# A change to a kernel

A Trainium2 kernel in Tile. Each change is traced through the code before it is run; then its result is given, and at the end why.

## The inputs

From the reference program:

~~~python
D_MODEL = 1024
BATCH = 1
SEQ = 256
DEPTH = 2
GRID_W = 64
CTX_LEN = 256
ROPE_THETA = 10000.0
NORM_EPS = 1e-6
LB_FLOOR = 1e-30
Q_BLOCK = 128
CHUNK = 64
DA_HEADS = 4
DA_QK_DIM = 64
DA_V_DIM = 2 * DA_QK_DIM
HG_HEADS = 4
HG_K_DIM = 64
HG_V_DIM = 64
GD_HEADS = 4
GD_K_DIM = 64
GD_V_DIM = 64
GD_CONV = 3
FFN_CONV = 3
D_FF = 2816
DA_QK_W = DA_HEADS * 2 * DA_QK_DIM
DA_V_W = DA_HEADS * DA_V_DIM
HG_K_W = HG_HEADS * HG_K_DIM
HG_V_W = HG_HEADS * HG_V_DIM
GD_K_W = GD_HEADS * GD_K_DIM
GD_V_W = GD_HEADS * GD_V_DIM
MIX_W = DA_V_W + HG_V_W + GD_V_W
IN_SPLIT = (DA_QK_W, DA_QK_W, DA_V_W, HG_K_W, HG_V_W, 2 * HG_K_W, HG_V_W,
            2 * GD_K_W + GD_V_W, 2 * GD_HEADS, 2 * GD_HEADS, GD_V_W)
IN_COLS = sum(IN_SPLIT)
F32 = jnp.float32
kernel_name = "hybrid_diffattn_hgrn2_gdn_convffn_dit"
_drawn_inputs = setup_inputs
def setup_inputs(seed: int = 0) -> dict:
    key = jax.random.key(seed)
    ks = jax.random.split(key, 24)
    def nrm(k, shape, s):
        return jax.random.normal(k, shape, F32) * s
    dt = jnp.exp(jax.random.uniform(ks[15], (DEPTH, 2, GD_HEADS), F32, math.log(1e-3), math.log(1e-1)))
    return {
        'x': nrm(ks[0], (BATCH, SEQ, D_MODEL), 1.0),
        'c': nrm(ks[1], (BATCH, D_MODEL), 1.0),
        'ctx': nrm(ks[2], (BATCH, CTX_LEN, D_MODEL), 1.0),
        'c_ctx': nrm(ks[3], (D_MODEL,), 1.0),
        'ada_w': nrm(ks[4], (DEPTH, D_MODEL, 6 * D_MODEL), 0.5 * D_MODEL ** -0.5),
        'ada_b': nrm(ks[5], (DEPTH, 6 * D_MODEL), 0.01),
        'norm_g': 1.0 + nrm(ks[6], (DEPTH, 4, D_MODEL), 0.02),
        'w_in': nrm(ks[7], (DEPTH, D_MODEL, IN_COLS), D_MODEL ** -0.5),
        'w_out': nrm(ks[8], (DEPTH, MIX_W, D_MODEL), MIX_W ** -0.5),
        'da_lambda': nrm(ks[9], (DEPTH, 4, DA_QK_DIM), 0.1),
        'da_subln_g': 1.0 + nrm(ks[10], (DEPTH, DA_V_DIM), 0.02),
        'hg_lb_logits': nrm(ks[11], (DEPTH, 2, HG_K_W), 0.1),
        'hg_norm_g': 1.0 + nrm(ks[12], (DEPTH, HG_V_DIM), 0.02),
        'gd_conv_w': nrm(ks[13], (DEPTH, GD_CONV, 2 * GD_K_W + GD_V_W), GD_CONV ** -0.5),
        'gd_a_log': jnp.log(jax.random.uniform(ks[14], (DEPTH, 2, GD_HEADS), F32, 1.0, 16.0)),
        'gd_dt_bias': dt + jnp.log(-jnp.expm1(-dt)),
        'gd_norm_g': 1.0 + nrm(ks[16], (DEPTH, GD_V_DIM), 0.02),
        'ffn_w_up': nrm(ks[17], (DEPTH, D_MODEL, 2 * D_FF), D_MODEL ** -0.5),
        'ffn_conv_w': nrm(ks[18], (DEPTH, FFN_CONV, 2 * D_FF), FFN_CONV ** -0.5),
        'ffn_conv_b': nrm(ks[19], (DEPTH, 2 * D_FF), 0.01),
        'ffn_w_down': nrm(ks[20], (DEPTH, D_FF, D_MODEL), D_FF ** -0.5),
    }
def setup_inputs(seed=0):
    import zlib
    import numpy as np
    out = dict(_drawn_inputs(seed))
    spreads = {}
    factors = {'norm_g': 2.873,
     'da_lambda': 4.228,
     'da_subln_g': 8.0,
     'hg_lb_logits': 8.0,
     'hg_norm_g': 8.0,
     'gd_norm_g': 8.0,
     'ffn_conv_b': 8.0}
    for name, (base, spread) in spreads.items():
        noise = np.random.default_rng([zlib.crc32(name.encode()), seed]).standard_normal(out[name].shape)
        drawn = base * np.exp(spread * noise) if base else spread * noise
        out[name] = jnp.asarray(drawn.astype(out[name].dtype))
    for name, factor in factors.items():
        out[name] = (out[name] * factor).astype(out[name].dtype)
    return out
~~~

## The kernel

This version passes the check below. Parts that the changes do not touch are left out, as marked.

~~~python
import itertools
import math
from contextlib import ExitStack
import numpy as np
import concourse.bacc as bacc
import concourse.bass as bass
import concourse.tile as tile
from concourse import mybir
from concourse.bass_utils import run_bass_kernel_spmd
F32 = mybir.dt.float32
F32R = mybir.dt.float32r
U32 = mybir.dt.uint32
# ... lines 13 to 15 left out
PSUM = bass.MemoryType.PSUM
P = 128
D = 1024
KT = 8
DEPTH = 2
NCTX = 256
NTOK = 512
# ... lines 23 to 30 left out
R2, RAW, WHI, WLO = 16, 4, 3, 2
W = ("raw", "whi", "wlo")
SPLIT = 4
BANKS = 'dh'
EDGE = (
    dict(mul=1, add=2, norm=4, lo=1, acc=1, dy=0, dx=0, wlo=2, nxt=0, fill=2, rate=5, hold=0),
    dict(mul=4, add=0, norm=3, lo=1, acc=1, dy=1, dx=0, wlo=2, nxt=0, fill=2, rate=36, hold=0),
    dict(mul=3, add=0, norm=3, lo=1, acc=0, dy=1, dx=8, wlo=2, nxt=2, fill=2, rate=5, hold=1),
    dict(mul=3, add=0, norm=3, lo=1, acc=0, dy=1, dx=0, wlo=2, nxt=0, fill=2, rate=5, hold=0),
)
RATE = ((103, 222, 32, 70, 10, 20), (90, 192, 89, 122, 3, 8))
# ... lines 42 to 45 left out
def in_columns():
# ... lines 47 to 55 left out
    for h2 in range(2):
        for kind in (ga, gb):
            for d in range(2):
                for hp in range(2):
                    ab.append(kind + d * 4 + hp * 2 + h2)
# ... lines 61 to 63 left out
for _name, _w in (("g", 32), ("adab", 48), ("subln", 1), ("lbl", 4), ("hgn", 1), ("gdn", 1),
# ... lines 65 to 70 left out
for _name, _w in (("ident", 128), ("ones", 128), ("sel", 2), ("sel8", 16), ("eps", 1), ("one", 1), ("bones", 128),
                  ("perm", 128), ("i64", 64), ("inc2", 128), ("ninc2", 128), ("pstr2", 128),
                  ("hgm", 6 * 64), ("cos", 256), ("sin", 256)):
# ... lines 74 to 76 left out
C_EARLY = C_OFF["bones"][0]
def constants():
# ... lines 79 to 83 left out
    put("ident", np.eye(P))
    put("ones", 1.0)
    same = (i[:, None] // 64) == (i[None] // 64)
    put("bones", same)
# ... lines 88 to 102 left out
    hg = []
    for lev in range(LEVELS):
        b = 1 << lev
        sib = (r // (2 * b)) == (j // (2 * b))
        rl, jl = (r // b) % 2 == 0, (j // b) % 2 == 0
        hg.append(sib & (rl != jl))
    put("hgm", np.concatenate(hg, 1))
    n_freq = 16
    freq = np.float32(10000.0) ** (-np.arange(n_freq, dtype=np.float32) / np.float32(n_freq))
# ... lines 112 to 115 left out
    put("eps", EPS)
    put("one", 1.0)
    put("sel", i[:, None] % 32 == np.arange(2)[None])
    put("sel8", i[:, None] % 16 == np.arange(16)[None])
    return c
TABLES = {"le": "natural_log_exp_and_others", "silu": "silu_and_others", "sig": "sigmoid_and_others"}
def order_of(d):
    return list(range(8)) if d == 0 else [3, 2, 1, 0, 7, 6, 5, 4]
class Kernel:
    def __init__(self, ctx, tc, I, out, dbg=None):
        self.tc, self.nc, self.I, self.out, self.dbg = tc, tc.nc, I, out, dbg
        self.table, self.table_ins, self.members, self.prev_members = None, None, [], []
        E = ctx.enter_context
# ... lines 129 to 143 stand in the diff
        t = self.pg(tag, name)
        return [t[:, :512], t[:, 512:]]
    def small(self, tag, w, bufs=2):
        return self.pool.tile([P, w], F32, tag=f"s{tag}", bufs=bufs, name=self.nm("s" + tag))
    def bank(self, p, name):
        return self.ps[p].tile([P, 512], F32, tag="b", name=self.nm(name))
    def dump(self, name, ap):
        if self.dbg is not None and name in self.dbg:
            self.nc.sync.dma_start(self.dbg[name], ap)
    def _dep(self, ins, names):
        x = getattr(ins, "ins", ins)
        for n in names:
            self.tc.add_manual_dep(
                x, n, mybir.DependencyInfo(mybir.DependencyClass.NoSync, mybir.DependencyReason.DATA), reason="table order")
        return x.name
    def tables(self, want):
# ... lines 160 to 162 left out
        names = list(self.members)
        if self.table_ins is not None:
            names.append(self.table_ins)
# ... lines 166 to 168 left out
    def act(self, out, in_, func, scale=1.0, bias=None, accum_out=None):
        want = {AF.Exp: "le", AF.Ln: "le", AF.Silu: "silu", AF.Sigmoid: "sig"}.get(func)
        kw = {}
        if bias is not None:
            kw["bias"] = bias
        if accum_out is not None:
            kw["accum_out"] = accum_out
        if want is not None:
            self.tables(want)
        ins = self.nc.scalar.activation(out, in_, func, scale=scale, **kw)
        if want is not None:
            self.members.append(self._dep(ins, [self.table_ins]))
# ... lines 181 to 193 left out
    def load_x(self, ly):
        self.x = []
        for k in range(KT):
            t = self.tmp("r2", "x")
            if ly == 0:
                self.nc.sync.dma_start(t, self.I["xT"][:, k, :])
            else:
                self.nc.sync.dma_start(t[:, NCTX:], self.xs[:, k, :])
            self.x.append(t)
    def C(self, name, a=0, b=None):
        o, w = C_OFF[name]
        return self.c[:, o + a:o + (w if b is None else b)]
    def V(self, ly, name, a=0, b=None):
        o, w = V_OFF[name]
        return self.v[ly][:, o + a:o + (w if b is None else b)]
    def load_raw(self, src, cols, tag="raw"):
        raw = self.pg(tag, "raw")
        self.nc.sync.dma_start(raw[:, :cols], src)
        return raw
    def wload(self, src, kg=8, m=128, pool=0, tags=W):
        nc = self.nc
        cols = kg * m
        raw = self.load_raw(src, cols, tags[0])
        hi = self.pg(tags[1], "whi", F32R)
        lo = self.pg(tags[2], "wlo", F32R)
        nc.scalar.copy(hi[:, :cols], raw[:, :cols])
        cut = (kg - pool) * m
        for e, a, b in ((nc.gpsimd, cut, cols), (nc.vector, 0, cut)):
            if a < b:
                e.tensor_sub(lo[:, a:b], raw[:, a:b], hi[:, a:b].bitcast(F32))
        view = lambda t: t[:, :cols].rearrange("p (k m) -> p k m", m=m)
        return view(hi), view(lo)
    def dense(self, ps, w, acts, lo, hi, order=None, first=True, last=True):
        nc = self.nc
        wh, wl = w
        ks = list(order or range(len(acts)))
        for k in ks:
            ah, al = acts[k][:, 0, lo:hi], acts[k][:, 1, lo:hi]
            nc.tensor.matmul(ps, wh[:, k, :], ah, start=first and k == ks[0], stop=False)
            nc.tensor.matmul(ps, wl[:, k, :], ah, start=False, stop=False)
            nc.tensor.matmul(ps, wh[:, k, :], al, start=False, stop=last and k == ks[-1])
# ... lines 235 to 245 left out
    def split_act(self, page, src, lo, hi, eng="v"):
# ... lines 247 to 251 left out
    def ada(self, ly, blocks, tags=("raw",), bank="d"):
        nc = self.nc
        mod = self.mod[ly]
# ... lines 255 to 267 left out
                nc.tensor.transpose(ps2[:, 128 * i:128 * i + 128], st[:, i * 128:(i + 1) * 128], self.C("ident"))
# ... lines 269 to 273 left out
    def ada_unit(self, u):
        nc = self.nc
        mod = self.mod[0]
        ps = self.bank("g", "ada")
# ... lines 278 to 315 left out
    def sumsq_mm(self, acc, src, a, b, last):
        if "ps" not in acc:
            acc["ps"] = self.bank("a", "ss")
            first = True
        else:
            first = False
        self.nc.tensor.matmul(acc["ps"][:, a:b], self.C("ones"), src[:, a:b], start=first, stop=last)
# ... lines 323 to 355 left out
    def norm_mod(self, ly, which, pages, k, r, a, b, e, A=None):
# ... lines 357 to 359 left out
        for s, c, d in self.streams(a):
            if c < b:
                B = self.ada_col(ly, 0 if which == 0 else 3, k, s)
                hi, lo = pages[k][:, 0, c:d], pages[k][:, 1, c:d]
# ... lines 364 to 369 left out
                    (nc.gpsimd if e["lo"] else nc.vector).tensor_sub(lo, t[:, c:d], hi.bitcast(F32))
# ... lines 371 to 397 left out
    def conv3(self, dst, ps, w3, bias):
# ... lines 399 to 405 left out
        pv = ps.rearrange("p (s t) -> p s t", s=n)
# ... lines 407 to 410 left out
        ps = self.bank("d", "in")
# ... lines 412 to 419 left out
    def proj_part(self, ly, idx, hT, a, b, dst, pool=0):
        w = self.wload(self.I["w_in"][ly, idx], 8, 128, pool or (EDGE[1]["nxt"] if b - a == 256 else 0))
        ps = self.bank("d", "in")
# ... lines 423 to 428 left out
    def head_end(self, o, gcol, gate, inv_n, ones, lo, p, tag, mtag):
        nc = self.nc
        sq = self.tmp(tag, "fsq")
        ps2 = self.bank(p, "fin")
        page = self.act_page(mtag, "mix")
        for s, a, b in self.streams(lo):
            nc.scalar.activation(sq[:, a:b], o[:, a:b], AF.Square)
            nc.tensor.matmul(ps2[:, a:b], ones, sq[:, a:b], start=True, stop=True)
        for s, a, b in self.streams(lo):
            self.act(sq[:, a:b], ps2[:, a:b], AF.Ln, scale=inv_n, bias=self.C("eps"))
            self.act(sq[:, a:b], sq[:, a:b], AF.Exp, scale=-0.5)
            nc.vector.scalar_tensor_tensor(o[:, a:b], o[:, a:b], gcol, sq[:, a:b], ALU.mult, ALU.mult)
            if gate is not None:
                nc.vector.tensor_mul(o[:, a:b], o[:, a:b], gate[:, a:b])
            self.split_act(page, o[:, a:b], a, b, "g")
        return page
    def bmm(self, pv, L, R, items):
        for n, c in enumerate(items):
            l, r = L(c), R(c)
            for h in (0, 64):
                self.nc.tensor.matmul(pv[h:h + 64, n], l[h:h + 64], r[h:h + 64], start=True, stop=True)
    def relay(self, p, dst, srcs):
        nc = self.nc
        ps = self.bank(p, "rel")
        n = 0
        for t, a, b in srcs:
            for c in range(a, b, 128):
                nc.tensor.transpose(ps[:, 128 * n:128 * n + 128], t[:, c:c + 128], self.C("ident"))
                n += 1
        pv = ps.rearrange("p (n e) -> p n e", e=128)
        dv = dst.rearrange("p (n two e) -> p n two e", two=2, e=64)
        for h in range(2):
            for q in range(2):
                o, i = dv[64 * h:64 * h + 64, :, q, :], pv[64 * q:64 * q + 64, :, 64 * h:64 * h + 64]
                if h == q:
                    nc.scalar.copy(o, i)
                else:
                    nc.vector.tensor_copy(o, i)
    def gdn_gates(self, ly, ab):
        nc = self.nc
        ps = self.bank("g", "abt")
        pv = ps[:, 0:64].rearrange("p (c j) -> p c j", j=8)
# ... lines 471 to 477 left out
        for hp in range(2):
            for d in range(2):
                j = d * 2 + hp
                src = lambda j: pv[:, :, j].rearrange("p (hf c) -> p hf c", hf=2)
# ... lines 482 to 495 left out
        for hp in range(2):
# ... lines 497 to 499 left out
        ps = self.bank("g", "gc")
        pg = ps[:, 0:64]
        lv = la.rearrange("p (q s c) -> p q s c", s=2, c=4)
        for s in range(2):
            po = pg[:, 16 * s:16 * s + 16].rearrange("p (q c) -> p q c", c=4)
            for h in (0, 64):
                nc.tensor.matmul(po[h:h + 64], self.C("inc2", 64 * s, 64 * s + 64)[h:h + 64], lv[h:h + 64, :, s, :], start=True, stop=True)
        nc.tensor.matmul(pg[:, 32:64], self.C("bones"), la, start=True, stop=True)
        gc = self.small("gc", 32)
        nc.vector.tensor_copy(gc.rearrange("p (q s c) -> p s q c", s=2, c=4), pg[:, 0:32].rearrange("p (s q c) -> p s q c", s=2, c=4))
        kd = self.small("kd", 32)
# ... lines 511 to 517 left out
    def gdn(self, ly, hp, G, kq, v, last, res):
# ... lines 519 to 522 left out
        hgm = self.C("hgm").rearrange("p (l t) -> p l t", t=64)
# ... lines 524 to 527 left out
            nc.tensor.matmul(ps[:, l:], self.C("bones"), sq[:, l:], start=True, stop=True)
# ... lines 529 to 533 left out
        for hf in range(2):
# ... lines 535 to 539 left out
            two = lambda ap: ap.unsqueeze(1).to_broadcast([P, 2, 4, 64])
# ... lines 541 to 546 left out
            nc.tensor.matmul(pb, self.C("bones"), E1, start=True, stop=True)
# ... lines 548 to 585 left out
            for lev in range(LEVELS):
                b = 1 << lev
                def joint(c0, c1, bit0):
                    ap = MT[:, 256 * bit0 + 64 * c0:256 * bit0 + 64 * c0 + 1]
                    return bass.AP(tensor=ap.tensor, offset=ap.offset,
                                   ap=[list(ap.ap[0]), [2 * b, (c1 - c0) * 32 // b], [b + (256 if bit0 == 0 else -256), 2], [1, b]])
                nb = lambda t: t.rearrange("p (n two b) -> p n two b", two=2, b=b)
                rt = self.tmp("g2", "rt")[:, 0:256]
                if lev:
                    ps = self.bank("g", "rt")
                    self.bmm(ck(ps), lambda c: Nv[:, c, :], lambda c: joint(c, c + 1, 0), range(4))
                    src = ps[:, 0:256]
                else:
                    src = mtx
# ... lines 600 to 608 left out
                ps2 = self.bank("g", "dT")
                self.bmm(ck(ps2), lambda c: ck(Mx)[:, c, :], lambda c: ck(rt)[:, c, :], range(4))
                nc.vector.tensor_tensor(joint(0, 4, 0), joint(0, 4, 0), nb(ps2[:, 0:256]), ALU.subtract)
                yield
            pF = self.pg("g", "gF")
            kt, R, U, Sst = pF[:, 0:512], pF[:, 512:1024], X, pC[:, 512:1024]
            def scaled(dst, src, n):
                nc.gpsimd.tensor_tensor(s4(dst), two(src), sel(n).rearrange("p (s c) -> p s c", s=2).unsqueeze(3).to_broadcast([P, 2, 4, 64]), ALU.mult)
            scaled(R, vtok, "beta")
            scaled(kt, ktok, "kd")
            yield
            rv, uv, kv, sv = ck(R), ck(U), ck(kt), ck(Sst)
            def pair(t, i):
                ap = t[:, 64 * (3 - i):64 * (3 - i) + 1]
                return bass.AP(tensor=ap.tensor, offset=ap.offset, ap=[list(ap.ap[0]), [64 + 128 * i, 2], [1, 64]])
            if carry is not None:
                nc.vector.tensor_copy(pair(Sst, 0), ck(carry))
            for i in range(4):
                js = (3 - i, 4 + i)
                if hf or i:
                    ps = self.bank("g", "ks")
                    pv = ck(ps)
                    self.bmm(pv, lambda j: kc[:, j % 4, :], lambda j: sv[:, j, :], js)
                    for s in range(2):
                        j = js[s]
                        nc.vector.scalar_tensor_tensor(rv[:, j, :], pv[:, s, :], sel("nbe")[:, j:j + 1], rv[:, j, :], ALU.mult, ALU.add)
                    yield
                ps = self.bank("g", "vn")
                self.bmm(ck(ps), lambda j: MTv[:, j, :], lambda j: rv[:, j, :], js)
                nc.scalar.copy(pair(U, i), ck(ps[:, 0:128]))
# ... lines 639 to 641 left out
                ps2 = self.bank("g", "kv")
                p2 = ck(ps2)
                self.bmm(p2, lambda j: kv[:, j, :], lambda j: uv[:, j, :], js)
                if i == 3:
                    carry = self.small("Scar", 128, 1)
                dst = pair(Sst, i + 1) if i < 3 else ck(carry)
                if hf == 0 and i == 0:
                    nc.vector.tensor_copy(dst, p2[:, 0:2])
                else:
                    for s in range(2):
                        nc.vector.scalar_tensor_tensor(dst[:, s], sv[:, js[s], :], gl[:, js[s]:js[s] + 1], p2[:, s, :], ALU.mult, ALU.add)
# ... lines 653 to 655 left out
            po = self.bank("g", "go")
            pv = ck(po)
            for c in range(4):
                items = []
                for s in (1, 0):
                    j = 4 * s + c
                    items.append((uv[:, j, :], SC[:, j, :]))
                    if hf or (c if s == 1 else 3 - c):
                        items.append((sv[:, j, :], qe[:, j, :]))
                for n, (l, r) in enumerate(items):
                    for h in (0, 64):
                        nc.tensor.matmul(pv[h:h + 64, c, :], l[h:h + 64], r[h:h + 64], start=n == 0, stop=n == len(items) - 1)
            if o is None:
                o = self.tmp("r2", "go")
                res[hp] = o
            nc.scalar.copy(o[:, 256 * hf:256 * hf + 256], po[:, 0:256])
            yield
    def hgrn_lb(self):
        nc = self.nc
        l = [self.V(i, "lbl") for i in range(DEPTH)]
# ... lines 676 to 685 left out
        self.lbs = []
        for ly in range(DEPTH):
            lb = self.cp.tile([P, 4], F32, name=f"lb{ly}")
            om = self.cp.tile([P, 4], F32, name=f"om{ly}")
            fl = self.cp.tile([P, 4], F32, name=f"fl{ly}")
            if ly == 0:
                nc.vector.tensor_sub(lb, e0, e0)
            else:
                nc.vector.tensor_add(lb, e0, e1)
                nc.vector.tensor_sub(lb, lb, e0)
            nc.vector.tensor_scalar(om, lb, -1.0, 1.0, ALU.mult, ALU.add)
            nc.vector.tensor_scalar(fl, lb, 1e-30, None, ALU.max)
            self.lbs.append((om, fl))
# ... lines 699 to 806 stand in the diff
        lt = self.tmp("d2", "lam")
        nc.sync.dma_start(lt[:, :256], self.I["lam"][ly])
        l = lt[:, :256].rearrange("p (a b d) -> p a b d", a=2, b=2)
        pr = lt[:, 256:384].rearrange("p (a d) -> p a d", a=2)
        nc.vector.tensor_tensor(pr, l[:, :, 0, :], l[:, :, 1, :], ALU.mult)
        s = self.small("ls", 2)
        nc.vector.reduce_sum(s, pr, axis=AX.X)
        self.act(s, s, AF.Exp)
        nl = self.cp.tile([P, 1], F32, name=f"nlam{ly}")
        nc.vector.tensor_sub(nl, s[:, 1:2], s[:, 0:1])
        nc.vector.tensor_scalar(nl, nl, -lam_init, None, ALU.add)
        gs = self.cp.tile([P, 1], F32, name=f"subg{ly}")
        nc.vector.tensor_scalar(gs, self.V(ly, "subln"), 1.0 - lam_init, None, ALU.mult)
        return nl, gs
    def da_values(self, dv):
        ps = self.bank("a", "vt")
        for tt in range(4):
            self.nc.tensor.transpose(ps[:, 128 * tt:128 * tt + 128], dv[:, 128 * tt:128 * tt + 128], self.C("ident"))
        vt = self.tmp("vt", "vt")
        self.nc.scalar.copy(vt, ps)
        return vt
    def rope(self, t):
        nc = self.nc
        t = t[:, NCTX:]
        ps = self.bank("a", "rope")
        nc.tensor.matmul(ps[:, :256], self.C("perm"), t, start=True, stop=True)
        r = self.tmp("d2", "rope")[:, :256]
        nc.vector.tensor_tensor(r, ps[:, :256], self.C("sin"), ALU.mult)
        nc.vector.tensor_tensor(t, t, self.C("cos"), ALU.mult)
        nc.vector.tensor_tensor(t, t, r, ALU.add)
    def da(self, ly, h, q, k, vt, nl, gs, last, res):
        nc = self.nc
        lo = NCTX if last else 0
        o = self.tmp("r2", "do")
        for s, a, b in self.streams(lo):
            nk = 2 if s == 0 else 4
            wts = []
            for qt in range(2):
                e, rc = [], []
                for m in range(2):
                    ps = self.bank("a", "sc")
# ... lines 848 to 851 left out
                    nc.vector.tensor_scalar(mx, mx, -0.125, None, ALU.mult)
                    em = self.tmp("d2", "em")[:, :128 * nk]
# ... lines 854 to 856 left out
                    e.append(em)
                    rc.append(sm)
                nc.vector.tensor_tensor(rc[1], rc[1], nl, ALU.mult)
                nc.vector.tensor_scalar(e[0], e[0], rc[0], None, ALU.mult)
                nc.vector.scalar_tensor_tensor(e[0], e[1], rc[1], e[0], ALU.mult, ALU.add)
                yield
                pt = self.bank("a", "wt")
                for kk in range(nk):
                    nc.tensor.transpose(pt[:, 128 * kk:128 * kk + 128], e[0][:, 128 * kk:128 * kk + 128], self.C("ident"))
                wt = self.tmp("r2", "wt")
                nc.scalar.copy(wt[:, :128 * nk], pt[:, :128 * nk])
                wts.append(wt)
                yield
            po = self.bank("a", "do")
            for qt in range(2):
                for kk in range(nk):
                    nc.tensor.matmul(po[:, 128 * qt:128 * qt + 128], vt[:, 128 * kk:128 * kk + 128], wts[qt][:, 128 * kk:128 * kk + 128],
                                     start=kk == 0, stop=kk == nk - 1)
            nc.scalar.copy(o[:, a:b], po[:, :256])
            yield
        res[h] = self.head_end(o, gs, None, 1.0 / 128, self.C("ones"), lo, "a", "r2", "qk")
        yield
    def weave(self, *lists, until=None, fill=0):
        gens = [[g, n, 0.0] for g, n in lists]
        stop = lists[until][0] if until is not None else None
        if fill and self.fill is not None:
            gens.append([self.fill, fill, 0.0])
        while any(x[0] is not self.fill for x in gens):
            x = min(gens, key=lambda x: x[2])
# ... lines 886 to 888 left out
            except StopIteration:
                gens.remove(x)
                if x[0] is self.fill:
                    self.fill = None
                if x[0] is stop:
                    return
    def drain(self):
        if self.fill is not None:
            self.weave((self.fill, 1))
            self.fill = None
    def mixers(self, ly, hT, last, pending):
        nc = self.nc
        rate = RATE[ly]
        qlo = NCTX if last else 0
        ab = self.tmp("r2", "ab")
        kq = [self.pg("kq", "kq").rearrange("p (s t) -> p s t", s=2) for hp in range(2)]
        gv = [self.tmp("r2", "gv") for hp in range(2)]
        gg, hg, hq = [[None] * 2 for i in range(3)]
        hf = [None] * 4
        R = {}
        tiles = []
        for hp in range(2):
            tiles += [(GD_K + hp, kq[hp][:, 0, :]), (GD_Q + hp, kq[hp][:, 1, :]), (GD_V + hp, gv[hp])]
        late = [(base + i, (l, i)) for base, l, n in ((HG_F, hf, 4), (HG_Q, hq, 2), (HG_G, hg, 2), (GD_G, gg, 2)) for i in range(n)]
        def part(idx, dst, a, b, pool=0):
            if a >= qlo or idx // 2 not in (GD_Q // 2, GD_G // 2, HG_Q // 2, HG_G // 2):
                if isinstance(dst, tuple):
                    l, i = dst
                    if l[i] is None:
                        l[i] = self.tmp("r2", "raw")
                    dst = l[i]
                yield from self.proj_part(ly, idx, hT, a, b, dst, pool)
        def finish(idx, dst, ps, a, b):
            if idx < GD_G:
                self.conv3(dst[:, a:b], ps[:, a:b], [self.V(ly, "cw", 3 * idx + j, 3 * idx + j + 1) for j in range(3)], None)
            else:
                self.evac(idx, dst[:, a:b], ps[:, a:b])
        def ab_proj(a, b):
            raw = self.load_raw(self.I["w_ab"][ly], 128).rearrange("p (k j) -> p k j", j=16)[:, 0:KT]
            w = self.pg("g", "wab", F32R)[:, :256].rearrange("p (k s j) -> p k s j", s=2, j=16)
            nc.scalar.copy(w[:, :, 0, :], raw)
            nc.vector.tensor_sub(w[:, :, 1, :], raw, w[:, :, 0, :].bitcast(F32))
            ps = self.bank("g", "ab")
# ... lines 932 to 935 left out
            nc.scalar.copy(ab[0:32, a:b], ps[0:32, a:b])
        def head(a, b, more):
            ab_proj(a, b)
            yield
            for n, (idx, dst) in enumerate(tiles + more):
                yield from part(idx, dst, a, b)
        def first():
            todo = list(zip(tiles, "ddaahh"))
            tags = [("raw", "qk", "fk")] * 4 + [("raw", "qk", "whi"), ("raw", "whi", "wlo")]
            run = []
            for v in range(KT + AHEAD):
                if v < KT:
                    pending.ada(v)
                    for (idx, dst), p in todo[TPU * v:TPU * v + TPU]:
                        w = self.wload(self.I["w_in"][ly, idx], tags=tags[len(run)])
                        run.append([idx, dst, self.bank(p, "in"), w, 0])
# ... lines 952 to 954 left out
                for x in run if u > 0 else ():
                    idx, dst, ps, w, done = x
                    self.dense(ps, w, hT, 0, NTOK, range(done, u), first=done == 0, last=u == KT)
                    x[4] = u
            ab_proj(0, NTOK)
            for idx, dst, ps, w, _ in run:
                finish(idx, dst, ps, 0, NTOK)
            yield
        def tail():
            for n, (idx, dst) in enumerate(late):
                yield from part(idx, dst, NCTX if last and n < 4 else qlo if n >= 4 else 0, NTOK, 8 if n < TPOOL and not last else 0)
        if last:
            self.weave((head(0, NCTX, late[:4]), EDGE[1]["rate"]), (pending, 16))
            self.weave((head(NCTX, NTOK, []), 1))
        else:
            self.weave((first(), 1))
        for idx, dst in tiles:
            l = qlo if idx // 2 == GD_Q // 2 else 0
            self.act(dst[:, l:], dst[:, l:], AF.Silu)
        G = self.gdn_gates(ly, ab)
        nl, gs = self.da_lambda(ly)
        mix = {}
        def gd():
            for hp in range(2):
                go = {}
                yield from self.gdn(ly, hp, G, kq[hp], gv[hp], last, go)
                mix[6 + hp] = self.head_end(go[hp], self.V(ly, "gdn"), gg[hp], 1.0 / 64, self.C("bones"), qlo, "g", "r2", "g")
                yield
        gd = gd()
        self.weave((tail(), 30), (gd, rate[5]), until=0)
        for t in hq + hg + gg:
            self.act(t[:, qlo:], t[:, qlo:], AF.Silu)
        FK = self.hgrn_gates(ly, hf)
        vts = {}
        def in_proj():
            seq = [("hi", HG_I, i, 0) for i in range(2)]
            for i in range(4):
                seq += [("dk", DA_K, i, 0), ("dv", DA_V, i, 0), ("dq", DA_Q, i, qlo)]
            for n, base, i, lo in seq:
                if n == "dk":
                    page = self.pg("qk", "qk")
                t = {"dk": lambda: page[:, :512], "dq": lambda: page[:, 512:]}.get(n, lambda: self.tmp("r2", "raw"))()
                yield from self.proj_copy(ly, base + i, hT, lo, t)
                if n in ("dk", "dq"):
                    self.rope(t)
# ... lines 1000 to 1016 stand in the diff
        return [mix[i] for i in range(8)]
    def ada_gen(self, blocks, bank="d", tags=("raw",)):
        for ly, j in blocks:
            self.ada(ly, [j], tags, bank)
            yield
    def out_proj(self, ly, mix, ss, a, b):
        for m in range(KT):
            e = EDGE[2 * ly]
            w = self.wload(self.I["w_out"][ly, m], pool=e["wlo"])
            ps = self.bank(BANKS[m % 2] if a and not ly else "d", "op")
            self.dense(ps[:, a:b], w, mix, a, b, ORDER)
            self.nc.scalar.activation(self.ys[m][:, a:b], ps[:, a:b], AF.Copy, scale=self.ada_gate(ly, 0)[:, m, a // 256:a // 256 + 1])
            self.sumsq_add(ss, "hv", m, ps[:, a:b], a, b, e["dy"], e["acc"])
            yield
    def sub_end(self, ly, which, ss, s, a, b, pages):
        e = EDGE[2 * ly + which]
        yield from self.residual(ly, which, self.ys, ss, s, a, b, e)
        if pages is not None:
            yield from self.norm_all(ly + which, 1 - which, pages, a, b, e)
    def sub_layer(self, ly, which, lo, work, pages):
        chain = None
        for s, a, b in self.streams(lo):
            ss = {}
            gens = [(work(ss, a, b), KT)]
            if chain is not None:
                gens.append((chain, 16))
            self.weave(*gens, fill=EDGE[2 * ly + which]["fill"] if chain is not None else 0)
            chain = self.sub_end(ly, which, ss, s, a, b, pages)
        return chain
    def ffn_up(self, ly, f, half, hT, a, b, u):
        ft = half * 22 + f
        w = self.wload(self.I["w_up"][ly, ft], pool=EDGE[2 * ly]["nxt"] if b - a == 256 else 0)
        ps = self.bank(BANKS[half], "up")
        self.dense(ps[:, a:b], w, hT, a, b)
        self.conv3(u[:, a:b], ps[:, a:b], [self.V(ly, "fw", 3 * ft + j, 3 * ft + j + 1) for j in range(3)],
                   self.V(ly, "fb", ft, ft + 1))
    def ffn_gate(self, us, lo):
# ... lines 1054 to 1056 left out
        self.split_act(page, us[0][:, lo:], lo, NTOK, "g")
        return page
    def ffn(self, ly, hT, lo, pending):
        nc = self.nc
        ys = None
        if lo:
            self.weave((pending, 16), fill=EDGE[2 * ly]["fill"])
            self.drain()
        gates = []
        def up_to(n):
            while len(gates) < n:
                us = self.halves("qk", "u")
                for half in range(2):
                    self.ffn_up(ly, len(gates), half, hT, lo, NTOK, us[half])
                gates.append(self.ffn_gate(us, lo))
        if lo == 0:
            us = [self.halves("qk", "u") for i in range(SPLIT)]
            def part(a, b):
                for i in range(SPLIT):
                    for half in range(2):
                        self.ffn_up(ly, i, half, hT, a, b, us[i][half])
                        yield
            self.weave((part(0, NCTX), EDGE[0]["rate"]), (pending, 16), fill=EDGE[2 * ly]["fill"])
            self.weave((part(NCTX, NTOK), 8), fill=EDGE[2 * ly]["fill"])
            self.drain()
            gates += [self.ffn_gate(u, lo) for u in us]
        for gi, (f0, fn) in enumerate(GROUPS):
            up_to(min(22, f0 + fn + 1))
            gT = gates[f0:f0 + fn]
            if ys is None:
                ys = self.ys = [self.tmp("r2", "yf") for m in range(KT)]
            def down(ss, a, b):
                for m in range(KT):
                    e = EDGE[2 * ly + 1]
                    tags = ("raw", "qk", "qk") if gi == 2 and a == lo and m in (2, 3) else W
                    w = self.wload(self.I[f"w_down{gi}"][ly, m], fn, pool=e["wlo"] if b - a == 256 else 0, tags=tags)
                    ps = self.bank(BANKS[m % 2], "dn")
# ... lines 1094 to 1096 left out
                    else:
                        nc.vector.tensor_tensor(ys[m][:, a:b], ys[m][:, a:b], ps[:, a:b], ALU.add)
                    if ss is not None:
                        self.sumsq_add(ss, "hv", m, ys[m][:, a:b], a, b, e["dy"], e["acc"])
                    yield
            if gi < len(GROUPS) - 1:
                self.weave((down(None, lo, NTOK), 1))
# ... lines 1104 to 1106 left out
    def run(self):
# ... lines 1108 to 1110 left out
        r = self.norm_x(0, NTOK, EDGE[0])
        hT = self.new_pages()
        self.mod = [self.cp.tile([P, 48, 2], F32, name=f"mod{ly}") for ly in range(DEPTH)]
        class Start:
            def ada(_, u):
# ... lines 1116 to 1120 left out
            def norm(_, u):
                self.norm_mod(0, 0, hT, u, r, 0, NTOK, EDGE[0], self.sc0)
        pending = Start()
        for ly in range(DEPTH):
            last = ly == DEPTH - 1
            lo = NCTX if last else 0
            if ly:
                pending = self.spill(pending)
            mix = self.mixers(ly, hT, last, pending)
            self.load_x(ly)
            for i, p in enumerate(mix):
                self.dump(f"mix{i}_{ly}", p.bitcast(F32))
            hT = self.new_pages()
            self.ys = [self.tmp("r2", "y") for m in range(KT)]
            pending = self.sub_layer(ly, 0, lo, lambda ss, a, b: self.out_proj(ly, mix, ss, a, b), hT)
            hT, pending = self.ffn(ly, hT, lo, pending)
        for k, _ in enumerate(pending):
            nc.sync.dma_start(self.out[:, k, :], self.x[k][:, NCTX:])
    def spill(self, chain):
        for n, _ in enumerate(chain):
            if n < KT:
                self.nc.sync.dma_start(self.xs[:, n, :], self.x[n][:, NCTX:])
            yield
def pack(inp):
    f = lambda a: np.ascontiguousarray(np.asarray(a, dtype=np.float32))
# ... lines 1146 to 1148 left out
    A["xT"] = f(tok.reshape(NTOK, KT, P).transpose(2, 1, 0))
# ... lines 1150 to 1161 left out
    for gi, (f0, fn) in enumerate(GROUPS):
# ... lines 1163 to 1172 left out
    for ly in range(DEPTH):
# ... lines 1174 to 1177 left out
        put(ly, "hgn", np.tile(np.asarray(inp["hg_norm_g"][ly]), 2)[:, None])
        put(ly, "gdn", np.tile(np.asarray(inp["gd_norm_g"][ly]), 2)[:, None])
        put(ly, "cw", np.asarray(inp["gd_conv_w"][ly]).reshape(3, 6, P).transpose(2, 1, 0).reshape(P, 18))
        put(ly, "fw", np.asarray(inp["ffn_conv_w"][ly]).reshape(3, 44, P).transpose(2, 1, 0).reshape(P, 132))
        put(ly, "fb", cols(inp["ffn_conv_b"][ly]))
        for name, src in (("alog", "gd_a_log"), ("dt", "gd_dt_bias")):
            a = np.asarray(inp[src][ly]).reshape(2, 2, 2)
            put(ly, name, np.concatenate([np.broadcast_to(a[:, :, h2].reshape(1, 4), (64, 4)) for h2 in range(2)], 0))
    A["vec"] = v
    A["lam"] = f(np.broadcast_to(f(inp["da_lambda"]).reshape(DEPTH, 1, 256), (DEPTH, P, 256)))
    return A
def build(nc, tc, I, out, dbg=None):
    with ExitStack() as ctx:
# ... lines 1191 to 1197 stand in the diff
        build(nc, tc, I, out)
    r = run_bass_kernel_spmd(nc, [arrays], core_ids=[0])
    y = r.results[0]["outT"]
    return np.ascontiguousarray(np.transpose(y, (2, 1, 0))).reshape(1, 256, D)
~~~

## The check

Each version is built for the chip and then run in the instruction-level simulator with its race detector on. The run must end, and the outputs must be finite and agree with the reference within bounds. A version can fail by a data race, a semaphore race, a deadlock, NaN or inf, wrong values, a read of memory that it has not written, or a refusal by the build. The simulator fills memory that was never written with NaN and refuses most reads of bytes that still belong to an earlier tile. Tile gives a tile its slot at its first write; tiles of one tag take their slots in the order in which the code first writes them, while other ready work may be reordered; a deadlock over slots is found when the kernel is built.

## Change 1, to the kernel above

~~~diff
--- before.py
+++ after.py
@@ -129,15 +129,26 @@
         self.cp = E(tc.tile_pool(name="cp", bufs=1))
         self.pool = E(tc.tile_pool(name="pool", bufs=1))
         self.ps = {n: E(tc.tile_pool(name=f"ps{n}", bufs=b, space=PSUM)) for n, b in (("d", 2), ("a", 2), ("g", 2), ("h", 2))}
-        self.BUFS = {"h": 8, "g": 5, "fk": 4, "qk": 5, "kq": 2, "r2": R2, "d2": 3, "g2": 3, "h2": 4, "hv": 2, "vt": 2, "raw": RAW, "whi": WHI, "wlo": WLO}
+        self.BUFS = {"h": 8, "g": 5, "fk": 2, "qk": 5, "kq": 2, "r2": R2, "d2": 3, "g2": 3, "h2": 5, "hv": 2, "vt": 2, "hq": 1, "ht": 1, "raw": RAW, "whi": WHI, "wlo": WLO}
         self.uid = 0
         self.ring = itertools.cycle(["g"] * 5 + ["kq"] * 2 + ["fk"] * 4)
-        self.memo, self.mod, self.fill = {}, {}, None
+        self.memo, self.mod, self.fill, self.fk_half = {}, {}, None, None
     def nm(self, s):
         self.uid += 1
         return f"{s}_{self.uid}"
     def pg(self, tag, name, dtype=F32):
+        if tag == "fk":
+            return self.fk_page(name, dtype)
         return self.pool.tile([P, 1024], dtype, tag=tag, bufs=self.BUFS[tag], name=self.nm(name))
+    def pg2(self, tag, name, dtype=F32, w=2048):
+        return self.pool.tile([P, w], dtype, tag=tag, bufs=self.BUFS[tag], name=self.nm(name))
+    def fk_page(self, name, dtype=F32):
+        if self.fk_half is None:
+            t = self.pg2("fk", name, dtype)
+            self.fk_half = t[:, 1024:]
+            return t[:, :1024]
+        t, self.fk_half = self.fk_half, None
+        return t
     def tmp(self, tag, name):
         return self.pool.tile([P, 512], F32, tag=tag, bufs=self.BUFS[tag], name=self.nm(name))
     def halves(self, tag, name):
@@ -699,108 +710,153 @@
     def hgrn_gates(self, ly, z):
         nc = self.nc
         om, fl = self.lbs[ly]
-        out = []
+        F2 = self.pg2("fk", "F2").rearrange("p (s t) -> p s t", s=2)
+        K2 = self.pg2("fk", "K2").rearrange("p (s t) -> p s t", s=2)
         for hp in range(2):
-            F2 = self.pg("fk", "F2").rearrange("p (s t) -> p s t", s=2)
-            K2 = self.pg("fk", "K2").rearrange("p (s t) -> p s t", s=2)
             for d in range(2):
                 j = d * 2 + hp
-                fs, ks = F2[:, 1 - d, :], K2[:, d, :]
+                fs, ks = (t[:, i, 512 * hp:512 * hp + 512] for t, i in ((F2, 1 - d), (K2, d)))
                 self.act(fs, z[j], AF.Sigmoid)
                 self.act(ks, z[j], AF.Sigmoid, scale=-1.0)
                 nc.vector.tensor_scalar(fs, fs, om[:, j:j + 1], fl[:, j:j + 1], ALU.mult, ALU.add)
                 nc.vector.tensor_scalar(ks, ks, om[:, j:j + 1], None, ALU.mult)
-            out.append((F2, K2))
-        return out
-    def hgrn(self, ly, hp, FK, hi, q, gate, last, res):
-        nc = self.nc
-        w0 = 4 if last else 0
-        lo = 64 * w0
-        nt = NTOK - lo
-        wk = lambda t: t.rearrange("p (w t) -> p w t", t=64)
+        return F2, K2
+    def flip(self, dst, src):
+        banks = [self.bank("h", "flip") for i in range(2)]
+        for i in range(2):
+            for n in range(4):
+                self.nc.tensor.transpose(banks[i][:, 128 * n:128 * n + 128], src[i][:, 128 * n:128 * n + 128], self.C("ident"))
+        self.nc.scalar.copy(dst[0], banks[0])
+        self.nc.vector.tensor_copy(dst[1], banks[1])
+    def hgrn(self, ly, FK, hi, q, gate, last, res):
+        nc = self.nc
+        n0 = 2 if last else 0
+        W = 2 * NTOK
+        segs = [(NCTX, NTOK), (NTOK + NCTX, W)] if last else [(0, W)]
         F2, K2 = FK
-        vt = self.tmp("hv", "hvt")
-        self.relay("h", vt, [(hi, 0, NTOK)])
-        vt = wk(vt)
+        vt = [self.tmp("hv", "hvt") for hp in range(2)]
+        self.flip(vt, hi)
         yield
         hgm = self.C("hgm").rearrange("p (l t) -> p l t", t=64)
-        Q2 = self.pg("h", "Q2").rearrange("p (s t) -> p s t", s=2)
-        kd = self.tmp("h2", "kd")
-        nc.gpsimd.tensor_add(kd[:, lo:], K2[:, 0, lo:], K2[:, 1, lo:])
-        nc.vector.tensor_tensor(Q2[:, :, lo:], F2[:, :, lo:], q[:, lo:].unsqueeze(1).to_broadcast([P, 2, nt]), ALU.mult)
-        T2 = self.pg("h", "T2")
-        Tl = [F2]
-        off = 0
-        for lev in range(1, 7):
-            n = 512 >> lev
-            t = T2[:, off:off + 2 * n].rearrange("p (s t) -> p s t", s=2)
-            off += 2 * n
-            pv = Tl[-1].rearrange("p s (n two) -> p s n two", two=2)
-            nc.vector.tensor_mul(t, pv[:, :, :, 0], pv[:, :, :, 1])
-            Tl.append(t)
-        Stot = self.tmp("h2", "Stot")
+        Q2 = self.pg2("hq", "Q2").rearrange("p (s t) -> p s t", s=2)
+        lo = NCTX if last else 0
+        kd = []
+        for hp in range(2):
+            a, b = NTOK * hp + lo, NTOK * hp + NTOK
+            t = self.tmp("h2", "kd")
+            nc.gpsimd.tensor_add(t[:, lo:], K2[:, 0, a:b], K2[:, 1, a:b])
+            nc.vector.tensor_tensor(Q2[:, :, a:b], F2[:, :, a:b], q[hp][:, lo:].unsqueeze(1).to_broadcast([P, 2, b - a]), ALU.mult)
+            kd.append(t)
+        T1 = self.pg2("ht", "T1", w=1056)
+        Fp = F2.rearrange("p s t -> p (s t)")
+        half = lambda t: t.rearrange("p (s t) -> p s t", s=2)
+        Tl = [F2, half(T1[:, 0:1024]), half(Fp[:, 0:512]), half(Fp[:, 512:768]), half(Fp[:, 768:896]), half(Fp[:, 896:960]),
+              half(T1[:, 1024:1056])]
+        def fold(lev):
+            pv = Tl[lev - 1].rearrange("p s (n two) -> p s n two", two=2)
+            nc.vector.tensor_mul(Tl[lev], pv[:, :, :, 0], pv[:, :, :, 1])
+        fold(1)
+        Stot = [self.tmp("h2", "Stot") for h in range(2)]
+        win = lambda t: t.rearrange("p (a n t) -> p a n t", a=2, t=64)
         def scores(kk, qq):
-            ps = self.bank("h", "hs")
-            self.bmm(wk(ps)[:, w0:], kk, qq, range(w0, 8))
+            ps = [self.bank("h", "hs") for h in range(2)]
+            for hp in range(2):
+                for n in range(n0, 4):
+                    for u in range(2):
+                        l, r = kk[hp][:, 128 * n + 64 * u:128 * n + 64 * u + 64], qq(hp, 128 * n + 64 * u)
+                        for h in range(2):
+                            g = slice(64 * h, 64 * h + 64)
+                            nc.tensor.matmul(win(ps[h])[64 * u:64 * u + 64, hp, n, :], l[g], r[g], start=True, stop=True)
             return ps
-        ps = scores(lambda w: kd[:, 64 * w:64 * w + 64], lambda w: q[:, 64 * w:64 * w + 64])
-        nc.scalar.copy(Stot[:, lo:], ps[:, lo:])
+        ps = scores(kd, lambda hp, t: q[hp][:, t:t + 64])
+        for h in range(2):
+            e = nc.scalar.copy if h else nc.vector.tensor_copy
+            e(win(Stot[h])[:, :, n0:], win(ps[h])[:, :, n0:])
         yield
         for lev in range(LEVELS):
             b = 1 << lev
-            nb = 512 // b
+            nb = W // b
             def joint(t, a, e):
                 ap = t[:, 0, a:e]
                 return bass.AP(tensor=ap.tensor, offset=ap.offset,
-                               ap=[list(ap.ap[0]), [2 * b, (e - a) // (2 * b)], [512 + b, 2], [1, b]])
-            kj = self.tmp("h2", "kj")
-            nc.scalar.copy(kj[:, lo:].rearrange("p (n two b) -> p n two b", two=2, b=b), joint(K2, lo, NTOK))
-            ps = scores(lambda w: kj[:, 64 * w:64 * w + 64], lambda w: joint(Q2, 64 * w, 64 * w + 64))
-            nc.vector.copy_predicated(
-                wk(Stot[:, lo:]), hgm[:, lev, :].unsqueeze(1).to_broadcast([P, 8 - w0, 64]).bitcast(U32), wk(ps[:, lo:]))
+                               ap=[list(ap.ap[0]), [2 * b, (e - a) // (2 * b)], [W + b, 2], [1, b]])
+            kj = [self.tmp("h2", "kj") for hp in range(2)]
+            for hp in range(2):
+                nc.scalar.copy(kj[hp][:, lo:].rearrange("p (n two b) -> p n two b", two=2, b=b),
+                               joint(K2, NTOK * hp + lo, NTOK * hp + NTOK))
+            ps = scores(kj, lambda hp, t: joint(Q2, NTOK * hp + t, NTOK * hp + t + 64))
+            for h in range(2):
+                for hp in ((0, 1) if last else (slice(0, 2),)):
+                    w = lambda t: (win(t)[:, hp, n0:, :] if last else t.rearrange("p (w t) -> p w t", t=64))
+                    nc.vector.copy_predicated(
+                        w(Stot[h]), hgm[:, lev, :].unsqueeze(1).to_broadcast([P, 2 if last else 8, 64]).bitcast(U32), w(ps[h]))
             T = Tl[lev]
-            def tot(a, first):
+            def tot(a, e, first):
                 s0, i0, step = (0, 2 * (a // (2 * b)) + 1, nb - 1) if first else (1, 2 * (a // (2 * b)) + 1, -nb - 1)
                 ap = T[:, s0, i0:i0 + 1]
                 return bass.AP(tensor=ap.tensor, offset=ap.offset,
-                               ap=[list(ap.ap[0]), [2, (NTOK - a) // (2 * b)], [step, 2], [0, b]])
-            nc.vector.tensor_tensor(joint(Q2, lo, NTOK), joint(Q2, lo, NTOK), tot(lo, True), ALU.mult)
-            nc.gpsimd.tensor_tensor(joint(K2, 0, NTOK), joint(K2, 0, NTOK), tot(0, False), ALU.mult)
-            yield
+                               ap=[list(ap.ap[0]), [2, (e - a) // (2 * b)], [step, 2], [0, b]])
+            for a, e in segs:
+                nc.vector.tensor_tensor(joint(Q2, a, e), joint(Q2, a, e), tot(a, e, True), ALU.mult)
+            for a in (0, NTOK):
+                nc.gpsimd.tensor_tensor(joint(K2, a, a + NTOK), joint(K2, a, a + NTOK), tot(a, a + NTOK, False), ALU.mult)
+            if lev:
+                fold(lev + 1)
+            yield
+            if not lev:
+                fold(2)
         Tw = Tl[6]
-        Sv = self.pg("h", "hst").rearrange("p (d w e) -> p d w e", d=2, e=64)
-        kt = self.pg("h", "hkt").rearrange("p (d w e) -> p d w e", d=2, e=64)
+        Sv = Fp.rearrange("p (d w e) -> p d w e", d=2, e=64)
         for d in range(2):
-            self.relay("h", kt[:, d].rearrange("p w e -> p (w e)"), [(K2[:, d, :], 0, NTOK)])
+            K2d = [K2[:, d, 0:512], K2[:, d, 512:1024]]
+            self.flip(K2d, K2d)
             yield
             order = order_of(d)
-            ps = self.bank("h", "hu")
-            pv = wk(ps)
-            self.bmm(pv, lambda w: kt[:, d, w, :], lambda w: vt[:, w, :], range(8))
+            ps = [self.bank("h", "hu") for u in range(2)]
+            for hp in range(2):
+                for n in range(4):
+                    for u in range(2):
+                        g = slice(64 * u, 64 * u + 64)
+                        for h in range(2):
+                            c = slice(128 * n + 64 * h, 128 * n + 64 * h + 64)
+                            nc.tensor.matmul(win(ps[u])[64 * h:64 * h + 64, hp, n, :], K2d[hp][g, c], vt[hp][g, c], start=True, stop=True)
             for i in range(7):
                 w, nx = order[i], order[i + 1]
+                pv = win(ps[w % 2])[:, :, w // 2, :]
                 if i == 0:
-                    nc.vector.tensor_copy(Sv[:, d, nx, :], pv[:, w, :])
+                    nc.vector.tensor_copy(Sv[:, d].rearrange("p (a w) e -> p a w e", a=2)[:, :, nx, :], pv)
                 else:
-                    nc.vector.scalar_tensor_tensor(Sv[:, d, nx, :], Sv[:, d, w, :], Tw[:, 1 - d, w:w + 1], pv[:, w, :], ALU.mult, ALU.add)
-            yield
-        po = self.bank("h", "ho")
-        pv = wk(po)
-        sv = wk(Stot)
-        for w in range(w0, 8):
-            items = [(vt[:, w, :], sv[:, w, :])]
-            if w != 0:
-                items.append((Sv[:, 0, w, :], Q2[:, 1, 64 * w:64 * w + 64]))
-            if w != 3:
-                items.append((Sv[:, 1, w, :], Q2[:, 0, 64 * w:64 * w + 64]))
-            for n, (l, r) in enumerate(items):
-                for h in (0, 64):
-                    nc.tensor.matmul(pv[h:h + 64, w, :], l[h:h + 64], r[h:h + 64], start=n == 0, stop=n == len(items) - 1)
-        o = self.tmp("h2", "ho")
-        nc.scalar.copy(o[:, lo:], po[:, lo:])
+                    for hp in range(2):
+                        nc.vector.scalar_tensor_tensor(Sv[:, d, 8 * hp + nx, :], Sv[:, d, 8 * hp + w, :],
+                                                       Tw[:, 1 - d, 8 * hp + w:8 * hp + w + 1], pv[:, hp, :], ALU.mult, ALU.add)
+            yield
+        po = [self.bank("h", "ho") for u in range(2)]
+        for hp in range(2):
+            for n in range(n0, 4):
+                ws = [2 * n + u for u in range(2)]
+                for u in range(2):
+                    g = slice(64 * u, 64 * u + 64)
+                    for h in range(2):
+                        c = slice(128 * n + 64 * h, 128 * n + 64 * h + 64)
+                        nc.tensor.matmul(win(po[u])[64 * h:64 * h + 64, hp, n, :], vt[hp][g, c], win(Stot[h])[g, hp, n, :],
+                                         start=True, stop=False)
+                items = [[(u, w, 1 - i) for i, skip in ((0, 0), (1, 3)) if w != skip] for u, w in enumerate(ws)]
+                for u in range(2):
+                    for i, (_, w, s) in enumerate(items[u]):
+                        for h in range(2):
+                            g = slice(64 * h, 64 * h + 64)
+                            nc.tensor.matmul(win(po[u])[g, hp, n, :], Sv[g, 1 - s, 8 * hp + w, :],
+                                             Q2[g, s, 512 * hp + 64 * w:512 * hp + 64 * w + 64],
+                                             start=False, stop=i == len(items[u]) - 1)
+        o = [self.tmp("h2", "ho") for hp in range(2)]
+        for hp in range(2):
+            for u in range(2):
+                (nc.scalar.copy if u else nc.vector.tensor_copy)(
+                    o[hp].rearrange("p (n u t) -> p n u t", u=2, t=64)[:, n0:, u, :], win(po[u])[:, hp, n0:, :])
         yield
-        res[4 + hp] = self.head_end(o, self.V(ly, "hgn"), gate, 1.0 / 64, self.C("bones"), lo, "h", "h2", "fk")
-        yield
+        for hp in range(2):
+            res[4 + hp] = self.head_end(o[hp], self.V(ly, "hgn"), gate[hp], 1.0 / 64, self.C("bones"), lo, "h", "h2", "fk")
+            yield
     def da_lambda(self, ly):
         nc = self.nc
         lam_init = 0.8 - 0.6 * math.exp(-0.3 * ly)
@@ -1000,17 +1056,16 @@
                 elif n == "dv":
                     vts[i] = self.da_values(t)
                 R[n, i] = t
-            R["done"] = True
-        def hgr(hp):
-            while "done" not in R:
+        def hgr():
+            while ("hi", 1) not in R:
                 yield
-            yield from self.hgrn(ly, hp, FK[hp], R["hi", hp], hq[hp], hg[hp], last, mix)
+            yield from self.hgrn(ly, FK, [R["hi", i] for i in range(2)], hq, hg, last, mix)
         def att():
             for h in range(4):
                 while ("dq", h) not in R:
                     yield
                 yield from self.da(ly, h, R["dq", h], R["dk", h], vts[h], nl, gs, last, mix)
-        gens = [(in_proj(), rate[0]), (gd, rate[1]), (hgr(0), rate[2]), (hgr(1), rate[2] - 1), (att(), rate[3])]
+        gens = [(in_proj(), rate[0]), (gd, rate[1]), (hgr(), rate[2]), (att(), rate[3])]
         gens.append((self.ada_gen([(ly, j) for j in ADA[ly]]), rate[4]))
         self.weave(*gens)
         self.fill = self.ada_gen([(l, j) for l in range(DEPTH) for j in FILL[ly][l]], "g", ("kq",))
@@ -1191,7 +1246,7 @@
         Kernel(ctx, tc, I, out, dbg).run()
 def kernel(**inputs):
     arrays = pack(inputs)
-    nc = bacc.Bacc("TRN2", target_bir_lowering=False, num_devices=1)
+    nc = bacc.Bacc("TRN2", target_bir_lowering=False, num_devices=1, dynamic_dma_scratch_size=1024)
     I = {n: nc.dram_tensor(n, a.shape, mybir.dt.from_np(a.dtype), kind="ExternalInput").ap() for n, a in arrays.items()}
     out = nc.dram_tensor("outT", (P, KT, 256), F32, kind="ExternalOutput").ap()
     with tile.TileContext(nc) as tc:
~~~

### Trace

1. The hunks, in order.
- `BUFS`: fk goes from 4 to 2, h2 from 4 to 5, and new tags hq and ht get 1 slot each. `pg("fk")` now hands out halves of a [128, 2048] tile.
- `hgrn_gates`: F2 and K2 become one `pg2("fk")` tile each and hold both `hp`.
- `flip` and `hgrn`: both `hp` in one pass, h banks taken in pairs, Q2 on hq, T1 on ht, and `Tl[2..5]` and `Sv` aliased into F2.
- `mixers`: a single `hgr()` that starts once `("hi", 1)` is in R.
- `kernel`: `dynamic_dma_scratch_size=1024`.

2. SBUF space per partition. fk was 4 × 4 KiB and is now 2 × 8 KiB, so it is unchanged. h2 adds 2 KiB, hq adds 8 KiB and ht adds 1056 × 4 = 4224 B, 14464 B in all. The Trainium skill, "SBUF — State Buffer", gives a 16 KiB DMA scratch. Read as bytes, 1024 frees 15360 B, which is 896 B more than the growth. Any remaining user of tag h sits in lines left out, so no total can be formed.

3. Does `fk_page` pair its halves cleanly?
- In `first()`, `tags` gives four fk requests for `whi`/`wlo` position 2, all F32R: tile A low and high, tile B low and high. `fk_half` ends as None. `run` fills in order, so all four halves are written before the matmuls finish, and two slots suffice.
- `self.ring` has four consecutive fk entries, an even count; `new_pages` is left out.
- `head_end(..., "fk")` is called twice, so `res[4]` and `res[5]` share one tile.
- The slot for that tile: F2 and K2 hold both slots. K2's last reader is the `hu` matmul on `K2d` for d = 1, and F2's is the `po` matmul on `Sv`. Both come before `split_act`, so a slot is free by then.
- In layer 1 the ring's fk pages hold hT, which is 2 tiles. `hgrn_gates` needs both slots, but `in_proj()` still reads hT afterwards. Before the change, the four fk slots were needed by F2/K2 × 2 in the same way. Which pages hT gets is decided in lines left out. The slot demand in bytes is the same, and pairing only ties neighbouring pages together.

4. h2 has 5 slots; which tiles are live?
- Written in order: kd0, kd1, Stot0, Stot1, which makes 4.
- Level 0: kj0 takes slot 5. kj1 needs a release, and kd0 is freed after the first `scores` matmuls, which precede it and do not depend on kj1.
- From then on Stot0, Stot1 and two kj are live. The next level's kj0 takes the spare slot and kj1 takes the slot of the previous kj0.
- At the end o0 and o1 need slots, and the kj tiles are dead. `sq` for hp 0 finds a slot as well. No cycle forms.

5. The h pool has 2 banks and each pair takes both. Each pair's readers (copies, `copy_predicated`, the state chain) need no further h bank. In `flip(K2d, K2d)` bank 0 gets transposes of `src[0]` and `dst[0]` overwrites `src[0]` after them; the same holds for index 1. `head_end` takes its bank after the `po` copies. hv has 2 slots for two vt tiles, the same peak as before.

6. Row tiles into one bank. The Trainium skill, "TensorE: Matmul & The Clock Gate", ties the row tile to the operands' start partition.
- `scores`: row group h writes `ps[h]`, so there is one row group per bank.
- `hu`: row group u writes `ps[u]`, also one per bank.
- `po`: the first set uses operands `vt[hp][g, c]` with g = rows 64u, writing `po[u]` partitions 64h for h = 0 and 1. The second set uses `Sv[g, ...]` with g = rows 64h, writing `po[u][g]`.

7. Following the `po` case with numbers, hp = 0, n = n0:
- M1: rows 0-63 to `po[0]` partitions 0-63.
- M2: rows 0-63 to `po[0]` partitions 64-127.
- M3 and M4: rows 64-127 to `po[1]` partitions 0-63 and 64-127.
- Then `Sv` matmuls for u = 0: h = 0 is rows 0-63 to `po[0]` partitions 0-63, and h = 1 is rows 64-127 to `po[0]` partitions 64-127, columns `[hp, n]`.

That last one accumulates (`start=False`) onto the bytes M2 wrote from row tile 0. Likewise the u = 1, h = 0 matmul (rows 0-63) accumulates onto the bytes M3 wrote from row tile 64. The old loop kept each quadrant pair with one row tile (`l[h:h+64]` to `pv[h:h+64]`), so this mixing is new.

8. What orders them? The Trainium skill, "PSUM — Partial Sum Buffer", says different row tiles may not access one bank at the same time, that software must synchronise them, and that two such writes of one tiling mode to one bank × quadrant raise a collision. Both are TensorE instructions in one tile, so Tile gives them queue order only. Matmuls start and end in program order, but those on different row tiles overlap in between. Between M2 and the conflicting write stand M3, M4 and one row-0 matmul. That spacing looks arranged, but no printed line adds a semaphore. Across trips it recurs: the last `Sv` matmul (rows 64-127, `po[1]`) is followed by the next n's M1, and later M2 writes `po[0]` partitions 64-127 from row 0 after row-64 writes there. The pair is not synchronised in the printed code.

9. Written-bits in `po`: M1 to M4 cover separate bank × quadrant pairs, and each group finishes before the next n's `start=True`. `items`: i = 0 gives s = 1, so `Sv[:, 0]` with `Q2[:, 1]`, skipping w = 0. i = 1 gives `Sv[:, 1]` with `Q2[:, 0]`, skipping w = 3. These match the unwritten first states of `order_of` (0 and 3).

10. Aliasing in F2.
- Level 0 `tot` reads `Tl[0]` = F2. `fold(2)` writes `Fp[:, 0:512]` after it, from T1, and the Q2 products have already read F2.
- `Tl[3..5]` occupy 512:960, disjoint from their sources. Sizes per side are 256, 128, 64, 32 and 16, and `nb = W // b` equals each row length.
- `fold(lev+1)` runs for lev 1 to 5, so `Tl[6]` is written, in T1.
- `Sv` has 16 windows per direction and overwrites Fp only after the last level; `Tw` lies outside it.

11. Layouts. vt is token-major: partition 64u + token, column 128n + feature. Stot[h] has key tokens on partition 64u, which matches `vt[hp][g, c]`. `pv = win(ps[w % 2])[:, :, w // 2, :]` fits w = 2n + u. With `last`, reads of `Stot`, `Q2` and `po` stay at `n0:` and w ≥ 4, which are all written. SBUF operand pairs start on the same partition.

12. Weighing. Slots, values and unwritten reads close on the printed lines, and space is tight but plausible. The one open fault is steps 7 and 8: `po` bytes written from two row tiles with only queue order between them. It is present on every build, first at layer 0, hp 0, n 0. The forecast is a PSUM conflict reported as a data race.

Verdict before the run: it fails with a data race (chance of passing: 42 in 100).

### Result

The version failed with a data race.

~~~text
PsumBankConflict: PSUM bank conflict (core 0): PE WRITE(ho_599_3558) and the earlier PE WRITE(ho_599_3558) both use PSUM bank 6, partitions 64-95, and nothing orders them: the earlier instruction is PE instruction #1970 and engine PE is only synchronized with PE instructions through #1960. PSUM collision: two Tensor Engine matmuls from different row tiles (stationary operands at SBUF partitions 0 and 64, tiling mode 64x64) write the same PSUM bank quadrant (partitions 64-127 and 64-127) without ordering. The PE array runs different row tiles of one tiling mode concurrently; on trn2 this is NRT error 1004 (PSUM_COLLISION) at 4 or more fp32 columns per matmul and silently wrong sums at 1-2 columns.
Prior Instruction I-3561 :  PE Matmult out=[dt.float32@ho_599_3558_set+32768:[[512, 64], [1, 64]]] in=[dt.float32@Stot_278_1653_set:[[512, 64], [1, 64]], dt.float32@hvt_251_1508_set+64:[[512, 64], [1, 64]]] start_tensor_calc=True stop_tensor_calc=False tile_size=(64, 64) tile_position=(0, 64) 
Current Instruction I-3565 :  PE Matmult out=[dt.float32@ho_599_3558_set+32768:[[512, 64], [1, 64]]] in=[dt.float32@Q2_273_1643_set+131072:[[2048, 64], [1, 64]], dt.float32@F2_205_1232_set+132096:[[2048, 64], [1, 64]]] start_tensor_calc=False stop_tensor_calc=True tile_size=(64, 64) tile_position=(64, 64) 
~~~

## Trying a fix

Step 7 found it, as M2 against the u = 0, h = 1 `Sv` matmul. I-3561 is M2 (`vt`, `Stot`), I-3565 that `Sv` matmul for w = 0; they share bank 6, partitions 64-95, from rows 0 and 64. Separate banks for these two writes, or a wait or an explicit drain between them, would cure it.

~~~diff
--- before.py
+++ after.py
@@ -834,5 +834,4 @@
         for hp in range(2):
             for n in range(n0, 4):
-                ws = [2 * n + u for u in range(2)]
                 for u in range(2):
                     g = slice(64 * u, 64 * u + 64)
@@ -840,5 +839,14 @@
                         c = slice(128 * n + 64 * h, 128 * n + 64 * h + 64)
                         nc.tensor.matmul(win(po[u])[64 * h:64 * h + 64, hp, n, :], vt[hp][g, c], win(Stot[h])[g, hp, n, :],
-                                         start=True, stop=False)
+                                         start=True, stop=True)
+        o = [self.tmp("h2", "ho") for hp in range(2)]
+        ov = [t.rearrange("p (n u t) -> p n u t", u=2, t=64) for t in o]
+        for hp in range(2):
+            for u in range(2):
+                (nc.scalar.copy if u else nc.vector.tensor_copy)(ov[hp][:, n0:, u, :], win(po[u])[:, hp, n0:, :])
+        po = [self.bank("h", "hc") for u in range(2)]
+        for hp in range(2):
+            for n in range(n0, 4):
+                ws = [2 * n + u for u in range(2)]
                 items = [[(u, w, 1 - i) for i, skip in ((0, 0), (1, 3)) if w != skip] for u, w in enumerate(ws)]
                 for u in range(2):
@@ -848,10 +856,8 @@
                             nc.tensor.matmul(win(po[u])[g, hp, n, :], Sv[g, 1 - s, 8 * hp + w, :],
                                              Q2[g, s, 512 * hp + 64 * w:512 * hp + 64 * w + 64],
-                                             start=False, stop=i == len(items[u]) - 1)
-        o = [self.tmp("h2", "ho") for hp in range(2)]
+                                             start=i == 0, stop=i == len(items[u]) - 1)
         for hp in range(2):
             for u in range(2):
-                (nc.scalar.copy if u else nc.vector.tensor_copy)(
-                    o[hp].rearrange("p (n u t) -> p n u t", u=2, t=64)[:, n0:, u, :], win(po[u])[:, hp, n0:, :])
+                nc.vector.tensor_tensor(ov[hp][:, n0:, u, :], ov[hp][:, n0:, u, :], win(po[u])[:, hp, n0:, :], ALU.add)
         yield
         for hp in range(2):
~~~

The first pair now takes only row group u in bank u; the second takes row group h only on partitions 64h, as the old loop did. Reusing the two h banks waits for the copies into `o`, which need no later bank. Every window has at least one `Sv` term, so the second pair is fully written. `o` is written while both `Stot` live: four of five h2 slots. The sum order changes slightly. A fault later in the run could still have been hidden. Chance of passing: 83 in 100.

The patched version passed the check.

The run confirms that separating the two products removes the conflict and exposes no further fault; the patched version was not run on a chip. The patch cures the fault. It gives up the single PSUM accumulation: the `Sv` products wait for the copies out of both h banks, and four VectorE adds into `o` are new. The rest of the change stays, and no other printed place of `hgrn` shows the slip.

## Why change 1 failed

The message and the Trainium skill, "PSUM — Partial Sum Buffer", give the same rule: writes from different row tiles of one tiling mode into one bank × quadrant need software ordering, and queue order is not enough. That page also quotes the vendor's wider form, which keeps different row tiles out of one bank at the same time; the collisions measured there and the check go by bank × quadrant. The second pair of the patched version still has both row tiles in each bank, on different quadrants, as the old loop had. In the kernel before the change both products used `l[h:h + 64]` into `pv[h:h + 64, w, :]`, one row tile per quadrant. On a chip (not run), an overlap of these 64-column writes raises PSUM_COLLISION, status 1004, by both sources.

The trace in hindsight. The forecast was right; steps 7 and 8 decided it, and step 8's count of three matmuls between the two writes matches the ids in the message. Step 2's sums recount (14464 B, 15360 B, 896 B); its reading of 1024 as bytes was a guess. Step 3 rested on `new_pages` and `act_page`, both left out; its statement that the ring's fk pages hold hT in layer 1 has no printed line behind it, since no printed line draws from `self.ring`. The run reached the simulator, so the build accepted the space of step 2 and the slot counts of steps 3 to 5. The mirror pair on `po[1]` named in step 7 is absent from the patched version.

To carry over. When a rewrite moves 64-row matmul operands to a new partition layout, list each matmul's operand start partition against its output bank and quadrant. Where terms of one accumulation group come from different row tiles of one tiling mode, order the writes with a wait or an explicit drain or, as here, give the terms separate PSUM tiles and add them after the first is evacuated.
